# A change to a kernel

A Trainium2 kernel in Tile for eight cores. Each change is traced through the code before it is run; then its result is given, and at the end why.

## The inputs

From the reference program:

~~~python
D_MODEL = 2048
BATCH = 1
SEQ = 256
DEPTH = 2
N_A_LAYERS = DEPTH // 2
N_B_LAYERS = DEPTH - N_A_LAYERS
CONV_WIDTH = 31
CONV_DIM = D_MODEL
HEAD_DIM = 128
N_HEADS = D_MODEL // HEAD_DIM
ATTN_DIM = N_HEADS * HEAD_DIM
DILATED_GROUPS = ((128, 1), (512, 4), (2048, 16))
N_GROUPS = len(DILATED_GROUPS)
BLOCK = 128
N_BUCKETS = 32
MAX_EXACT = N_BUCKETS // 2
MAX_DISTANCE = 2048
EPS = 1e-6
kernel_name = "yoco_conformer_dilated_hybrid"
_drawn_inputs = setup_float32
def setup_float32(seed: int = 0) -> dict:
    key = jax.random.key(0)
    ks = jax.random.split(key, 16)
    f32 = jnp.float32
    D, E = D_MODEL, CONV_DIM
    nrm = lambda k, shape, scale: jax.random.normal(k, shape, f32) * scale
    return {
        "x": nrm(ks[0], (BATCH, SEQ, D), 1.0),
        "a_norm": 1.0 + nrm(ks[1], (N_A_LAYERS, D), 0.02),
        "a_w_in": nrm(ks[2], (N_A_LAYERS, D, 3 * E), D ** -0.5),
        "a_conv_w": nrm(ks[3], (N_A_LAYERS, CONV_WIDTH, E), CONV_WIDTH ** -0.5),
        "a_conv_b": nrm(ks[4], (N_A_LAYERS, E), 0.02),
        "a_ln_g": 1.0 + nrm(ks[5], (N_A_LAYERS, E), 0.02),
        "a_ln_b": nrm(ks[6], (N_A_LAYERS, E), 0.02),
        "a_w_out": nrm(ks[7], (N_A_LAYERS, E, D), E ** -0.5),
        "kv_norm": 1.0 + nrm(ks[8], (D,), 0.02),
        "w_kv": nrm(ks[9], (D, 2 * N_GROUPS * ATTN_DIM), D ** -0.5),
        "b_norm": 1.0 + nrm(ks[10], (N_B_LAYERS, D), 0.02),
        "b_w_in": nrm(ks[11], (N_B_LAYERS, D, (N_GROUPS + 1) * ATTN_DIM), D ** -0.5),
        "b_w_out": nrm(ks[12], (N_B_LAYERS, ATTN_DIM, D), ATTN_DIM ** -0.5),
        "rel_bias": nrm(ks[13], (N_BUCKETS, N_HEADS), 0.2),
        "final_norm": 1.0 + nrm(ks[14], (D,), 0.02),
    }
def setup_float32(seed=0):
    import zlib
    import numpy as np
    out = dict(_drawn_inputs(seed))
    spreads = {}
    factors = {'a_norm': 5.271,
     'a_conv_b': 3.67,
     'a_ln_g': 6.616,
     'a_ln_b': 7.917,
     'kv_norm': 8.0,
     'b_norm': 8.0,
     'rel_bias': 3.376,
     'final_norm': 2.785}
    for name, (base, spread) in spreads.items():
        noise = np.random.default_rng([zlib.crc32(name.encode()), seed]).standard_normal(out[name].shape)
        drawn = base * np.exp(spread * noise) if base else spread * noise
        out[name] = __import__('jax').numpy.asarray(drawn.astype(out[name].dtype))
    for name, factor in factors.items():
        out[name] = (out[name] * factor).astype(out[name].dtype)
    return out
def setup_inputs():
    return {k: jnp.asarray(v).astype(jnp.bfloat16) for k, v in setup_float32(0).items()}
~~~

## The kernel

This version passes the check below. Parts that the changes do not touch are left out, as marked.

~~~python
import math
import ml_dtypes
import numpy as np
from concourse import bass, mybir
BF = mybir.dt.bfloat16
HF = mybir.dt.float16
F32 = mybir.dt.float32
ACT = mybir.ActivationFunctionType
ALU = mybir.AluOpType
AX = mybir.AxisListType
ENG = mybir.EngineType
D = 2048
S = 256
KT = 16
TAPS = 31
PAD = TAPS - 1
EPS = 1e-6
HD = 128
NG = 3
NEG = -1.0e30
GROUP = [list(range(8))]
ALL = ("core_a", "core_b", "hbm")
# ... lines 23 to 35 left out
def _bucket(d):
    if d < 16:
        return d
    v = np.float32(math.log(d / 16.0) / math.log(2048 / 16) * 16)
    return min(16 + int(v), 31)
def _tables():
    onehot = np.zeros((32, 384), np.float32)
    mask = np.zeros((2, NG, 384), np.float32)
    for x in range(384):
        d = 255 - x
        if d >= 0:
            onehot[_bucket(d), x] = 1.0
        for g, (win, dil) in enumerate(((128, 1), (512, 4), (2048, 16))):
            ok = d >= 0 and d % dil == 0 and d // dil <= win // dil
            mask[:, g, x] = 0.0 if ok else NEG
    return onehot, mask
def kernel(tc, ins, outs):
# ... lines 53 to 57 left out
    with (
        tc.tile_pool(name="cst", bufs=1) as cst,
        tc.tile_pool(name="wts", bufs=8) as wts,
        tc.tile_pool(name="act", bufs=1) as sb,
        tc.tile_pool(name="tmp", bufs=2) as tmp,
        tc.tile_pool(name="drm", bufs=1, space=bass.MemoryType.DRAM) as drm,
        tc.tile_pool(name="ps", bufs=3, space=bass.MemoryType.PSUM) as ps,
        tc.tile_pool(name="psb", bufs=2, space=bass.MemoryType.PSUM) as psb,
        tc.tile_pool(name="pso", bufs=1, space=bass.MemoryType.PSUM) as pso,
    ):
        st_all = sb.tile([8, 2, 256], F32, name="st_all")
        y_all = sb.tile([128, 2, 8, 2, 128], HF, name="y_all")
        ss_all = sb.tile([8, 2, 128], F32, name="ss_all")
        xk_all = sb.tile([128, 2, 8, 2, 128], HF, name="xk_all")
        xb_all = sb.tile([128, 2, 8, 2, 128], HF, name="xb_all")
        o_all = y_all
        f_all = xk_all[:].rearrange("p h r c f -> p h r (c f)").bitcast(BF)
        fs_all = sb.tile([128, 2, 8, 1], F32, name="fs_all")
# ... lines 76 to 82 left out
        ):
            sems = list(cc.sems)
            def bcast(out_ap, in_ap, pattern):
                sem = sems.pop(0)
                inc = cc.remote_dma_broadcast_einops(out_ap, in_ap, remote_sem=sem, repeat=pattern)
                trig = cc.last_trigger
                cc.wait_inc(sem, inc, acquire=[out_ap])
                return trig
            def after(inst, dep):
                tc.add_manual_dep(
                    inst.ins,
                    dep.ins.name,
                    mybir.DependencyInfo(mybir.DependencyClass.Sync, mybir.DependencyReason.DATA),
                    reason="dma pacing",
                )
            nc.scalar.preload_act_table_set("natural_log_exp_and_others")
            x_d = ins["x"].rearrange("o (t p) d -> p (o t) d", p=128)
            xin = [tmp.tile([128, D], BF, tag="xs", bufs=3, name="xin%d" % h) for h in range(2)]
            for q in range(2):
                nc.sync.dma_start(out=xin[0][:, q * 1024:(q + 1) * 1024], in_=x_d[:, 0, q * 1024:(q + 1) * 1024])
            rows_p = cst.tile([16, 128], BF, name="rows_p")
            nc.vector.memset(rows_p[:], 0.0)
            rows = cst.tile([16, 128], BF, name="rows")
            rows_c = cst.tile([64, 128], BF, name="rows_c")
            nc.sync.dma_start(out=rows[0:16, :], in_=ins["a_norm"][0, :].rearrange("(k p) -> k p", p=128))
            nc.sync.dma_start(out=rows_c[0:31, :], in_=ins["a_conv_w"][0, :, 0:128])
            nc.sync.dma_start(out=rows_c[31:62, :], in_=ins["a_conv_w"][0, :, 128:256])
            pid = nc.sync.partition_id()
            def wload(name, view, parts=2, dep=None):
                t = wts.tile([128, KT, 256], BF, tag="w", name=name)
                v = view.rearrange("(k p) e -> p k e", p=128)
                n = KT // parts
                for i in range(parts):
                    di = nc.sync.dma_start(out=t[:, i * n:(i + 1) * n, :], in_=v[:, i * n:(i + 1) * n, :])
                    if dep is not None:
                        after(di, dep)
                return t
            def colsl(w, part):
                return w[:, bass.ds(pid * 256 + part * D, 256)]
            a_w = ins["a_w_in"][0]
            w_b = wload("w_b", colsl(a_w, 1))
            for q in range(2):
                nc.sync.dma_start(out=xin[1][:, q * 1024:(q + 1) * 1024], in_=x_d[:, 1, q * 1024:(q + 1) * 1024])
            w_a = wload("w_a", colsl(a_w, 0))
            for i, nm in enumerate(("a_conv_b", "a_ln_g", "a_ln_b", "kv_norm", "b_norm")):
                v = ins[nm][0, :] if nm != "kv_norm" else ins[nm][:]
                nc.sync.dma_start(out=rows_p[2 * i:2 + 2 * i, :], in_=v.rearrange("(k p) -> k p", p=128))
            w_z = wload("w_z", colsl(a_w, 2))
            g = nc.gpsimd
            idf = cst.tile([128, 128], F32, name="idf")
            g.memset(idf[:], 1.0)
            g.affine_select(
                out=idf[:], in_=idf[:], compare_op=ALU.is_equal, fill=0.0, base=0, pattern=[[-1, 128]], channel_multiplier=1
            )
            idb = cst.tile([128, 128], BF, name="idb")
            g.tensor_copy(idb[:], idf[:])
            xr = sb.tile([128, 2, 256], BF, name="xr")
            nc.sync.dma_start(out=xr[:], in_=ins["x"][:, :, bass.ds(pid * 256, 256)].rearrange("o (t p) d -> p (o t) d", p=128))
            oh = cst.tile([32, 384], BF, name="oh")
            nc.sync.dma_start(out=oh[:], in_=oh_d[:, :])
            rb = cst.tile([32, 2], BF, name="rb")
            nc.sync.dma_start(out=rb[:], in_=ins["rel_bias"][:, :])
            mk = cst.tile([2 * NG, 384], F32, name="mk")
            nc.sync.dma_start(out=mk[:], in_=mask_d.rearrange("a b f -> (a b) f"))
            gf = cst.tile([128, 256], BF, name="gf")
            nc.sync.dma_start(out=gf[:], in_=ins["final_norm"][:].partition_broadcast(128))
            jrev = cst.tile([128, 128], BF, name="jrev")
            nc.sync.dma_start(out=jrev[:], in_=jrev_d[:, :])
            w_oa = wload("w_oa", ins["a_w_out"][0])
            wz_t = cst.tile([128, 512], BF, name="wz_t")
            nc.vector.memset(wz_t[:], 0.0)
            epsb = cst.tile([128, 1], F32, name="epsb")
            nc.vector.memset(epsb[:], EPS)
            mean_c = cst.tile([128, 1], BF, name="mean_c")
            nc.vector.memset(mean_c[:], 1.0 / D)
            mean_h = cst.tile([128, 1], HF, name="mean_h")
            nc.vector.memset(mean_h[:], 1.0 / D)
            ones8 = cst.tile([8, 128], F32, name="ones8")
            nc.vector.memset(ones8[:], 1.0)
            onesf = cst.tile([128, 128], F32, name="onesf")
            nc.vector.memset(onesf[:], 1.0)
            sc_bc = sb.tile([128, 2, 256], F32, name="sc_bc")
            sci_tok = sb.tile([128, 2], F32, name="sci_tok")
            pw = pso.tile([128, 512], F32, tag="po", name="pw")
            for i in range(9):
                nc.tensor.matmul(pw[:], wz_t[:, 0:128], wz_t[:], start=True, stop=True)
            def rstd_from(out, ms, tmp_tile):
                nc.scalar.activation(tmp_tile, ms, ACT.Ln, bias=epsb[:], scale=1.0)
                nc.scalar.activation(out, tmp_tile, ACT.Exp, scale=-0.5)
            def sg1(e, in_, **kw):
                nc.scalar.activation(e, in_, ACT.Exp, scale=-1.0, **kw)
            def sg2(e):
                nc.vector.tensor_scalar(e, e, 1e18, 1.0, ALU.min, ALU.add)
            def sg3(e):
                nc.scalar.activation(e, e, ACT.Ln)
                nc.scalar.activation(e, e, ACT.Exp, scale=-1.0)
            def sigmoid(e, in_):
                sg1(e, in_)
                sg2(e)
                sg3(e)
            prm_a = cst.tile([128, 96], F32, name="prm_a")
            prm = cst.tile([128, 16], F32, name="prm")
            hT = sb.tile([128, 2, KT, 128], HF, tag="hT", name="hT")
            scs = []
            rss = []
            def x_norm(h):
                ssa = tmp.tile([128, 4], F32, tag="ssa", name="ssa")
                for q in range(4):
                    cs = slice(q * 512, (q + 1) * 512)
                    sq = tmp.tile([128, 512], BF, tag="sqj%d" % (q % 2), name="sq")
                    if q % 2 == 0:
                        nc.scalar.activation(
                            sq[:], xin[h][:, cs], ACT.Square, scale=D ** -0.5, accum_out=ssa[:, q:q + 1]
                        )
                    else:
                        nc.vector.scalar_tensor_tensor(
                            sq[:], xin[h][:, cs], 1.0 / D, xin[h][:, cs], ALU.mult, ALU.mult, accum_out=ssa[:, q:q + 1]
                        )
                ss = tmp.tile([128, 1], F32, tag="ss", name="ss")
                nc.vector.reduce_sum(ss[:], ssa[:], axis=AX.X)
                rs = tmp.tile([128, 1], F32, tag="rs", name="rs")
                rstd_from(rs[:], ss[:], ss[:])
                dd = tmp.tile([128, 2, 128], BF, tag="dd", name="dd")
                nc.vector.tensor_scalar(dd[:, 0, :], idf[:], rs[:], None, ALU.mult)
                nc.vector.scalar_tensor_tensor(dd[:, 1, :], idf[:], rs[:], dd[:, 0, :], ALU.mult, ALU.subtract)
                rss.append(rs)
                return dd
            def x_scale(h):
                rs = rss[h]
                sc = tmp.tile([128, 2], F32, tag="sc", name="sc")
                nc.vector.tensor_scalar(sc[:, 0:1], rs[:], 1.0, None, ALU.min)
                nc.vector.reciprocal(sc[:, 1:2], sc[:, 0:1])
                nc.vector.tensor_copy(sci_tok[:, h:h + 1], sc[:, 1:2])
                scs.append(sc)
            def x_tr(h, dd):
                for q in range(4):
                    pt = ps.tile([128, 4, 128], F32, tag="pj", name="pt")
                    for j in range(4):
                        k = q * 4 + j
                        for i in range(2):
                            nc.tensor.matmul(
                                pt[:, j, :], xin[h][:, k * 128:(k + 1) * 128], dd[:, i, :], start=(i == 0), stop=(i == 1)
                            )
                    if q == 1:
                        for j in range(4):
                            k = q * 4 + j
                            nc.scalar.mul(hT[:, h, k, :], pt[:, j, :], prm_a[:, k:k + 1])
                    else:
                        nc.vector.tensor_tensor(
                            hT[:, h, q * 4:q * 4 + 4, :],
                            pt[:],
                            prm_a[:, q * 4:q * 4 + 4].unsqueeze(2).to_broadcast([128, 4, 128]),
                            ALU.mult,
                        )
            dg = cst.tile([128, 2, TAPS, 128], BF, name="dg")
            pa = ps.tile([128, 512], BF, tag="pj", name="pa")
            nc.tensor.transpose(pa[:, 0:16], rows[0:16, :], idb[0:16, 0:16])
            nc.tensor.transpose(pa[:, 32:94], rows_c[0:62, :], idb[0:62, 0:62])
            dd0 = x_norm(0)
            nc.scalar.copy(prm_a[:, 32:94], pa[:, 32:94])
            nc.scalar.copy(prm_a[:, 0:16], pa[:, 0:16])
            for ct in range(2):
                g.affine_select(
                    out=dg[:, ct],
                    in_=prm_a[:, 32 + 31 * ct:63 + 31 * ct].unsqueeze(2).to_broadcast([128, TAPS, 128]),
                    compare_op=ALU.is_equal,
                    fill=0.0,
                    base=0,
                    pattern=[[0, TAPS], [-1, 128]],
                    channel_multiplier=1,
                )
            x_tr(0, dd0)
            x_scale(0)
            u = sb.tile([128, 2, PAD + S], HF, name="u")
            nc.vector.memset(u[:, :, 0:PAD], 0.0)
            szA = sb.tile([128, 2, S], F32, name="szA")
            def newA():
                return ps.tile([128, 2, 128], F32, tag="pj", name="pA")
            def projA(p, w, h, cts=(0, 1)):
                for ct in cts:
                    for k in range(KT):
                        nc.tensor.matmul(
                            p[:, ct, :], w[:, k, ct * 128:(ct + 1) * 128], hT[:, h, k, :], start=(k == 0), stop=(k == KT - 1)
                        )
            def newE():
                return tmp.tile([128, 2, 128], F32, tag="eb", bufs=3, name="e")
            def u_mul(h, p, sg):
                nc.vector.tensor_tensor(u[:, :, PAD + h * 128:PAD + (h + 1) * 128], p[:], sg[:], ALU.mult)
            def z_mul(h, p, sg):
                nc.vector.tensor_tensor(szA[:, :, h * 128:(h + 1) * 128], p[:], sg[:], ALU.mult)
            c_sb = sb.tile([128, 2, 2, 128], HF, name="c_sb")
            csq = sb.tile([128, 2, 2, 128], BF, name="csq")
# ... lines 275 to 281 left out
            def params():
                pr = ps.tile([128, 512], BF, tag="pj", name="pr")
                nc.tensor.transpose(pr[:, 0:16], rows_p[:], idb[0:16, 0:16])
                nc.vector.tensor_copy(prm[:], pr[:, 0:16])
                nc.vector.tensor_scalar(prm[:, 10:12], prm[:, 4:6], -1.0, None, ALU.mult)
            def conv(h, cts=(0, 1)):
                for ct in cts:
                    p = ps.tile([128, 512], F32, tag="pj", name="pc")
                    for i in range(TAPS):
                        nc.tensor.matmul(
                            p[:, 0:128],
                            dg[:, ct, i, :],
                            u[:, ct, h * 128 + i:h * 128 + i + 128],
                            start=(i == 0),
                            stop=(i == TAPS - 1),
                        )
                    nc.vector.tensor_scalar(c_sb[:, h, ct, :], p[:, 0:128], cb(ct), None, ALU.add)
                    nc.scalar.activation(csq[:, h, ct, :], p[:, 0:128], ACT.Square, bias=cb(ct))
            def stats(h):
                p = pso.tile([128, 512], F32, tag="po", name="pst")
                for ct in range(2):
                    nc.tensor.matmul(p[0:1, 0:128], mean_h[:], c_sb[:, h, ct, :], start=(ct == 0), stop=(ct == 1))
                for ct in range(2):
                    nc.tensor.matmul(p[0:1, 128:256], mean_c[:], csq[:, h, ct, :], start=(ct == 0), stop=(ct == 1))
                st = tmp.tile([1, 256], F32, tag="st", name="st")
                nc.scalar.copy(st[:], p[0:1, 0:256])
                trig["e1%d" % h] = bcast(st_all[:, h, :], st[:], "R p f -> S (R p) f")
            def ln_mm(h):
                p = pso.tile([128, 2, 128], F32, tag="po", name="pl")
                nc.tensor.matmul(p[:].rearrange("p a b -> p (a b)"), ones8[:], st_all[:, h, :], start=True, stop=True)
                return p
            def ln_rs(h, p):
                d = tmp.tile([128, 2, 128], F32, tag="d", name="d")
                va = tmp.tile([128, 128], F32, tag="va", name="va")
                mu = tmp.tile([128, 128], F32, tag="m2", name="mu")
                nc.vector.tensor_copy(mu[:], p[:, 0, :])
                nc.vector.tensor_tensor(va[:], mu[:], p[:, 0, :], ALU.mult)
                nc.vector.tensor_tensor(va[:], p[:, 1, :], va[:], ALU.subtract)
                nc.vector.tensor_scalar(va[:], va[:], 0.0, None, ALU.max)
                rstd_from(va[:], va[:], va[:])
                nc.vector.tensor_tensor(
                    d[:], c_sb[:, h, :, :], mu[:].unsqueeze(1).to_broadcast([128, 2, 128]), ALU.subtract
                )
                return d, va
            def ln_x(h, d, va, e):
                for ct in range(2):
                    nc.vector.scalar_tensor_tensor(d[:, ct, :], d[:, ct, :], lg(ct), va[:], ALU.mult, ALU.mult)
                    sg1(e[:, ct, :], d[:, ct, :], bias=nlb(ct))
            def ln_q(h, d, q):
                for ct in range(2):
                    nc.vector.scalar_tensor_tensor(
                        q[:, ct, :], d[:, ct, :], lb(ct), szA[:, ct, h * 128:(h + 1) * 128], ALU.add, ALU.mult
                    )
            def ln_y(h, q, e):
                y = tmp.tile([128, 2, 128], HF, tag="y", name="y")
                for ct in range(2):
                    nc.vector.tensor_tensor(y[:, ct, :], q[:, ct, :], e[:, ct, :], ALU.mult)
                    trig["e2%d" % h] = bcast(y_all[:, h, :, ct, :], y[:, ct, :], "R p f -> S p R f")
            x1T = sb.tile([128, 2, S], F32, name="x1T")
            xres = sb.tile([128, 2, S], F32, name="xres")
            bsrc = sb.tile([128, 2, 2, 128], HF, name="bsrc")
            def prep_s(h):
                dsc = tmp.tile([128, 2, 128], F32, tag="d", name="dsc")
                for i in range(2):
                    nc.vector.tensor_scalar(dsc[:, i, :], idf[:], scs[h][:, i:i + 1], None, ALU.mult)
                p = ps.tile([128, 512], F32, tag="pj", name="psc")
                nc.tensor.matmul(p[:, 0:256], onesf[:], dsc[:].rearrange("p a b -> p (a b)"), start=True, stop=True)
                nc.scalar.copy(sc_bc[:, h, :], p[:, 0:256])
            def prep_x(h):
                pt = ps.tile([128, 4, 128], BF, tag="pj", name="pt")
                for ct in range(2):
                    nc.tensor.transpose(pt[:, ct, :], xr[:, h, ct * 128:(ct + 1) * 128], idb[:])
                nc.vector.tensor_copy(xres[:, :, h * 128:(h + 1) * 128], pt[:, 0:2, :])
            KORD = list(range(0, KT, 2)) + list(range(1, KT, 2))
            def outA(h, ct, sq):
                hs = slice(h * 128, (h + 1) * 128)
                p = ps.tile([128, 512], F32, tag="pj", name="pO")
                for k in KORD:
                    nc.tensor.matmul(
                        p[:, 0:128],
                        w_oa[:, k, ct * 128:(ct + 1) * 128],
                        y_all[:, h, k // 2, k % 2, :],
                        start=(k == KORD[0]),
                        stop=(k == KORD[-1]),
                    )
                ksrc = tmp.tile([128, 128], HF, tag="ksrc", name="ksrc")
                nc.vector.tensor_tensor(x1T[:, ct, hs], p[:, 0:128], xres[:, ct, hs], ALU.add)
                nc.vector.scalar_tensor_tensor(
                    ksrc[:], x1T[:, ct, hs], gk(ct), sc_bc[:, h, 0:128], ALU.mult, ALU.mult
                )
                trig["e3%d" % h] = bcast(xk_all[:, h, :, ct, :], ksrc[:], "R p f -> S p R f")
                nc.scalar.activation(sq[:, ct, :], x1T[:, ct, hs], ACT.Square)
            def bsrc_e3b(h):
                hs = slice(h * 128, (h + 1) * 128)
                for ct in range(2):
                    nc.vector.scalar_tensor_tensor(
                        bsrc[:, h, ct, :], x1T[:, ct, hs], gb(ct), sc_bc[:, h, 0:128], ALU.mult, ALU.mult
                    )
                trig["e3b%d" % h] = bcast(xb_all[:, h], bsrc[:, h], "R p c f -> S p R c f")
            def ssx(h, sq):
                p = pso.tile([128, 512], F32, tag="po", name="pss")
                for ct in range(2):
                    nc.tensor.matmul(p[0:1, 0:128], mean_c[:], sq[:, ct, :], start=(ct == 0), stop=(ct == 1))
                st = tmp.tile([1, 128], F32, tag="st3", name="st3")
                nc.scalar.copy(st[:], p[0:1, 0:128])
                trig["e3s%d" % h] = bcast(ss_all[:, h, :], st[:], "R p f -> S (R p) f")
            rbc = sb.tile([128, S], F32, name="rbc")
            rtok = sb.tile([128, 2], F32, name="rtok")
            def rstdB(h):
                p = pso.tile([128, 512], F32, tag="po", name="pr")
                nc.tensor.matmul(p[:, 0:128], ones8[:], ss_all[:, h, :], start=True, stop=True)
                nc.tensor.matmul(p[:, 128:129], ss_all[:, h, :], ones8[:, 0:1], start=True, stop=True)
                l1 = tmp.tile([128, 129], F32, tag="l1", name="l1")
                rstd_from(l1[:], p[:, 0:129], l1[:])
                nc.vector.tensor_tensor(rtok[:, h:h + 1], l1[:, 128:129], sci_tok[:, h:h + 1], ALU.mult)
                nc.vector.tensor_tensor(rbc[:, h * 128:(h + 1) * 128], l1[:, 0:128], sc_bc[:, h, 128:256], ALU.mult)
            v_sb = sb.tile([128, 2, NG, 256], BF, name="v_sb")
            def mmV(gi, h):
                p = ps.tile([128, 512], F32, tag="pj", name="pV")
                for k in KORD:
                    nc.tensor.matmul(
                        p[:, 0:256], xk_all[:, h, k // 2, k % 2, :], w_v[gi][:, k, :], start=(k == KORD[0]), stop=(k == KORD[-1])
                    )
                return p
            def evV(gi, h, p):
                nc.scalar.mul(v_sb[:, h, gi, :], p[:, 0:256], rtok[:, h:h + 1])
            def projT(w, src, hd):
                p = ps.tile([128, 512], F32, tag="pj", name="pT")
                for k in KORD:
                    nc.tensor.matmul(
                        p[:, 0:256],
                        w[:, k, hd * 128:(hd + 1) * 128],
                        src[:, :, k // 2, k % 2, :],
                        start=(k == KORD[0]),
                        stop=(k == KORD[-1]),
                    )
                return p
            brev = []
            def bias_tiles():
                rb3 = cst.tile([32, 2, NG], BF, name="rb3")
                nc.vector.tensor_copy(rb3[:], rb[:].unsqueeze(2).to_broadcast([32, 2, NG]))
                pb = pso.tile([128, 512], F32, tag="po", name="pb")
                nc.tensor.matmul(pb[0:2 * NG, 0:384], rb3[:].rearrange("p a b -> p (a b)"), oh[:], start=True, stop=True)
                brow = cst.tile([2 * NG, 384], BF, name="brow")
                nc.vector.tensor_tensor(brow[:], mk[:], pb[0:2 * NG, 0:384], ALU.add)
                bd = drm.tile([2 * NG, 384], BF, name="bd")
                g.dma_start(out=bd[:], in_=brow[:])
                return bd
            def bias_load(bd, dep):
                for t in range(2):
                    n = 128 * (t + 1)
                    bt = cst.tile([128, 2, NG, n], BF, name="brev%d" % t)
                    src = bass.AP(bd[:].tensor, bd[:].offset + 128 * (1 - t), [[1, 128], [384, 6], [1, n]])
                    bi = g.dma_start(out=bt[:].rearrange("p a b f -> p (a b) f"), in_=src)
                    after(bi, dep)
                    brev.append(bt)
            def mmK(hd, h):
                p = ps.tile([128, 512], F32, tag="pj", name="pK")
                for k in KORD:
                    nc.tensor.matmul(
                        p[:, 0:128],
                        w_k[0][:, k, hd * 128:(hd + 1) * 128],
                        xk_all[:, h, k // 2, k % 2, :],
                        start=(k == KORD[0]),
                        stop=(k == KORD[-1]),
                    )
                return p
            def evK(hd, h, p):
                hs = slice(h * 128, (h + 1) * 128)
                nc.vector.tensor_tensor(kT[:, hd, 0, hs], p[:, 0:128], rbc[:, hs], ALU.mult)
            w_kv = ins["w_kv"]
            b_w = ins["b_w_in"][0]
            w_v = [None] * NG
            w_k = [None] * NG
            w_v[0] = wload("w_v0", colsl(w_kv, 1))
            p_b0 = newA()
            projA(p_b0, w_b, 0)
            dd1 = x_norm(1)
            e_b0 = newE()
            sigmoid(e_b0[:], p_b0[:])
            p_a0 = newA()
            projA(p_a0, w_a, 0)
            x_scale(1)
            u_mul(0, p_a0, e_b0)
            x_tr(1, dd1)
            params()
            prep_s(0)
            conv(0, (0,))
            prep_s(1)
            conv(0, (1,))
            p_z0 = newA()
            projA(p_z0, w_z, 0, (0,))
            stats(0)
            w_v[1] = wload("w_v1", colsl(w_kv, 3), dep=trig["e10"])
            projA(p_z0, w_z, 0, (1,))
            e_z0 = newE()
            sigmoid(e_z0[:], p_z0[:])
            p_b1 = newA()
            projA(p_b1, w_b, 1, (0,))
            z_mul(0, p_z0, e_z0)
            pl = ln_mm(0)
            d, va = ln_rs(0, pl)
            projA(p_b1, w_b, 1, (1,))
            e_b1 = newE()
            sg1(e_b1[:], p_b1[:])
            e_y = newE()
            ln_x(0, d, va, e_y)
            sg2(e_b1[:])
            sg3(e_b1[:])
            q = tmp.tile([128, 2, 128], F32, tag="q", name="q")
            for ct in range(2):
                sg2(e_y[:, ct, :])
                sg3(e_y[:, ct, :])
            ln_q(0, d, q)
            ln_y(0, q, e_y)
            w_v[2] = wload("w_v2", colsl(w_kv, 5), dep=trig["e20"])
            p_a1 = newA()
            projA(p_a1, w_a, 1)
            u_mul(1, p_a1, e_b1)
            prep_x(0)
            prep_x(1)
            bd = bias_tiles()
            conv(1)
            sq0 = tmp.tile([128, 2, 128], BF, tag="sqx", name="sqx")
            outA(0, 0, sq0)
            stats(1)
            outA(0, 1, sq0)
            bsrc_e3b(0)
            w_k[0] = wload("w_k0", colsl(w_kv, 0), dep=trig["e30"])
            p_z1 = newA()
            projA(p_z1, w_z, 1, (0,))
            pl = ln_mm(1)
            d, va = ln_rs(1, pl)
            projA(p_z1, w_z, 1, (1,))
            e_z1 = newE()
            sg1(e_z1[:], p_z1[:])
            e_y = newE()
            ln_x(1, d, va, e_y)
            sg2(e_z1[:])
            sg3(e_z1[:])
            q = tmp.tile([128, 2, 128], F32, tag="q", name="q")
            for ct in range(2):
                sg2(e_y[:, ct, :])
                sg3(e_y[:, ct, :])
            z_mul(1, p_z1, e_z1)
            ln_q(1, d, q)
            ln_y(1, q, e_y)
            w_k[1] = wload("w_k1", colsl(w_kv, 2), dep=trig["e21"])
            kqT = sb.tile([128, 2, 2, NG, S], HF, tag="hT", name="kqT")
            kT = kqT[:, 0]
            qT = kqT[:, 1]
            ssx(0, sq0)
            p = mmV(0, 0)
            rstdB(0)
            evV(0, 0, p)
            evV(1, 0, mmV(1, 0))
            p = mmV(2, 0)
            evV(2, 0, p)
            sq1 = tmp.tile([128, 2, 128], BF, tag="sqx", name="sqx")
            outA(1, 0, sq1)
            outA(1, 1, sq1)
            w_k[2] = wload("w_k2", colsl(w_kv, 4), dep=trig["e31"])
            p0 = mmK(0, 0)
            ssx(1, sq1)
            evK(0, 0, p0)
            p1 = mmK(1, 0)
            bsrc_e3b(1)
            evK(1, 0, p1)
            dep = trig["e3b1"]
            w_q = [wload("w_q%d" % gi, colsl(b_w, gi), dep=dep) for gi in range(NG)]
# ... lines 552 to 554 left out
            szB = sb.tile([128, 2, S], F32, name="szB")
            y2 = sb.tile([128, 2, 2, 128], HF, name="y2")
            def projK(gi, hd):
                p = projT(w_k[gi], xk_all, hd)
                nc.vector.tensor_tensor(kT[:, hd, gi, :], p[:, 0:256], rbc[:], ALU.mult)
            def projQ(gi, hd):
                p = projT(w_q[gi], xb_all, hd)
                nc.vector.scalar_tensor_tensor(qT[:, hd, gi, :], p[:, 0:256], HD ** -0.5, rbc[:], ALU.mult, ALU.mult)
            def projZ(hd):
                p = projT(w_zb, xb_all, hd)
                zz = tmp.tile([128, S], F32, tag="zz", name="zz")
                nc.vector.tensor_tensor(zz[:], p[:, 0:256], rbc[:], ALU.mult)
                e = tmp.tile([128, S], F32, tag="ez", name="ez")
                sigmoid(e[:], zz[:])
                nc.vector.tensor_tensor(szB[:, hd, :], zz[:], e[:], ALU.mult)
            def att_s(hd, t):
                n = 128 * (t + 1)
                s = psb.tile([128, 1024], F32, tag="big", name="s")
# ... lines 573 to 582 left out
                nm = tmp.tile([128, 1], F32, tag="nm", name="nm")
                nc.vector.reduce_max(nm[:], sv, axis=AX.X, negate=True)
                pe = tmp.tile([128, 768], BF, tag="pe", name="pe")
                den = tmp.tile([128, 1], F32, tag="den", name="den")
                nc.scalar.activation(pe[:, 0:NG * n], sv, ACT.Exp, bias=nm[:], accum_out=den[:])
                return pe, den
            def att_d(pe, den):
                rd = tmp.tile([128, 1], F32, tag="rd", name="rd")
                nc.vector.reciprocal(rd[:], den[:])
                dr = tmp.tile([128, 128], BF, tag="dr", name="dr")
                nc.vector.tensor_scalar(dr[:], idb[:], rd[:], None, ALU.mult)
                return pe, dr
            def att_t(t, pe, dr):
                nblk = NG * (t + 1)
                ptp = psb.tile([128, 2, 512], F32, tag="big", name="ptp")
                hb = (nblk + 1) // 2
                pts = tmp.tile([128, 2, 384], BF, tag="pts", name="pts")
# ... lines 600 to 609 left out
                return pts
            def att_o(hd, t, pts, po):
                nb = t + 1
                hb = (NG * nb + 1) // 2
                for b in range(NG * nb):
                    gi, kb = b // nb, b % nb
                    nc.tensor.matmul(
                        po[:, t * 128:(t + 1) * 128],
                        v_sb[:, kb, gi, hd * 128:(hd + 1) * 128],
                        pts[:, b // hb, (b % hb) * 128:(b % hb + 1) * 128],
                        start=(b == 0),
                        stop=(b == NG * nb - 1),
                    )
            def att_y(hd, t, po):
                ts = slice(t * 128, (t + 1) * 128)
                nc.vector.tensor_tensor(y2[:, t, hd, :], po[:, ts], szB[:, hd, ts], ALU.mult)
            def send_y(hd, t):
                bcast(o_all[:, t, :, hd, :], y2[:, t, hd, :], "R p f -> S p R f")
            x1r = sb.tile([128, 2, 256], F32, name="x1r")
            def x1tok(h):
                p = ps.tile([128, 512], F32, tag="pj", name="px")
                for ct in range(2):
                    nc.tensor.transpose(p[:, ct * 128:(ct + 1) * 128], x1T[:, ct, h * 128:(h + 1) * 128], idf[:])
                nc.scalar.copy(x1r[:, h, :], p[:, 0:256])
# ... lines 634 to 652 left out
            po = pso.tile([128, 512], F32, tag="po", name="po0")
# ... lines 654 to 669 left out
            zz = tmp.tile([128, S], F32, tag="zz", name="zz")
            nc.vector.tensor_tensor(zz[:], p[:, 0:256], rbc[:], ALU.mult)
            e = tmp.tile([128, S], F32, tag="ez", name="ez")
            sg1(e[:], zz[:])
            a11 = att_d(*a11)
            x2 = sb.tile([128, 2, 256], F32, name="x2")
            x2g = sb.tile([128, 2, 256], BF, name="x2g")
            fs = sb.tile([128, 2, 1], F32, name="fs")
            pf = [ps.tile([128, 512], F32, tag="pj", name="pF%d" % h) for h in range(2)]
            def outB(h, hd):
                for r in range(8):
                    nc.tensor.matmul(
                        pf[h][:, 0:256],
                        o_all[:, h, r, hd, :],
                        w_ob[:, 2 * r + hd, :],
                        start=(hd == 0 and r == 0),
                        stop=(hd == 1 and r == 7),
                    )
# ... lines 688 to 692 left out
            po = pso.tile([128, 512], F32, tag="po", name="po1")
# ... lines 694 to 702 left out
            for h in range(2):
                nc.vector.tensor_tensor(x2[:, h, :], pf[h][:, 0:256], x1r[:, h, :], ALU.add)
                jk = tmp.tile([128, 256], BF, tag="jk", name="jk")
# ... lines 706 to 710 left out
            for h in range(2):
                sf = tmp.tile([128, 1], F32, tag="sf", name="sf")
                nc.vector.reduce_sum(sf[:], fs_all[:, h, :, 0], axis=AX.X)
                rstd_from(sf[:], sf[:], sf[:])
                ot = tmp.tile([128, 8, 256], BF, tag="xs", bufs=3, name="ot")
# ... lines 716 to 718 left out
~~~

## The check

Each version is built for the chip and then run in the instruction-level simulator with its race detector on. The run must end, and the outputs must be finite and agree with the reference within bounds. A version can fail by a data race, a semaphore race, a deadlock, NaN or inf, wrong values, a read of memory that it has not written, or a refusal by the build. The simulator fills memory that was never written with NaN and refuses most reads of bytes that still belong to an earlier tile. Tile gives a tile its slot at its first write; tiles of one tag take their slots in the order in which the code first writes them, while other ready work may be reordered; a deadlock over slots is found when the kernel is built.

## Change 1, to the kernel above

~~~diff
--- before.py
+++ after.py
@@ -107,6 +107,8 @@
             nc.sync.dma_start(out=rows[0:16, :], in_=ins["a_norm"][0, :].rearrange("(k p) -> k p", p=128))
             nc.sync.dma_start(out=rows_c[0:31, :], in_=ins["a_conv_w"][0, :, 0:128])
             nc.sync.dma_start(out=rows_c[31:62, :], in_=ins["a_conv_w"][0, :, 128:256])
+            for q in range(2):
+                nc.sync.dma_start(out=xin[1][:, q * 1024:(q + 1) * 1024], in_=x_d[:, 1, q * 1024:(q + 1) * 1024])
             pid = nc.sync.partition_id()
             def wload(name, view, parts=2, dep=None):
                 t = wts.tile([128, KT, 256], BF, tag="w", name=name)
@@ -121,8 +123,6 @@
                 return w[:, bass.ds(pid * 256 + part * D, 256)]
             a_w = ins["a_w_in"][0]
             w_b = wload("w_b", colsl(a_w, 1))
-            for q in range(2):
-                nc.sync.dma_start(out=xin[1][:, q * 1024:(q + 1) * 1024], in_=x_d[:, 1, q * 1024:(q + 1) * 1024])
             w_a = wload("w_a", colsl(a_w, 0))
             for i, nm in enumerate(("a_conv_b", "a_ln_g", "a_ln_b", "kv_norm", "b_norm")):
                 v = ins[nm][0, :] if nm != "kv_norm" else ins[nm][:]
@@ -149,6 +149,8 @@
             jrev = cst.tile([128, 128], BF, name="jrev")
             nc.sync.dma_start(out=jrev[:], in_=jrev_d[:, :])
             w_oa = wload("w_oa", ins["a_w_out"][0])
+            idh = cst.tile([128, 128], HF, name="idh")
+            g.tensor_copy(idh[:], idf[:])
             wz_t = cst.tile([128, 512], BF, name="wz_t")
             nc.vector.memset(wz_t[:], 0.0)
             epsb = cst.tile([128, 1], F32, name="epsb")
@@ -185,27 +187,26 @@
             hT = sb.tile([128, 2, KT, 128], HF, tag="hT", name="hT")
             scs = []
             rss = []
-            def x_norm(h):
-                ssa = tmp.tile([128, 4], F32, tag="ssa", name="ssa")
-                for q in range(4):
-                    cs = slice(q * 512, (q + 1) * 512)
-                    sq = tmp.tile([128, 512], BF, tag="sqj%d" % (q % 2), name="sq")
-                    if q % 2 == 0:
-                        nc.scalar.activation(
-                            sq[:], xin[h][:, cs], ACT.Square, scale=D ** -0.5, accum_out=ssa[:, q:q + 1]
-                        )
-                    else:
-                        nc.vector.scalar_tensor_tensor(
-                            sq[:], xin[h][:, cs], 1.0 / D, xin[h][:, cs], ALU.mult, ALU.mult, accum_out=ssa[:, q:q + 1]
-                        )
+            def x_sq(h, ssa, q, on_act):
+                cs = slice(q * 512, (q + 1) * 512)
+                sq = tmp.tile([128, 512], BF, tag="sqj%d" % on_act, name="sq")
+                if on_act:
+                    nc.scalar.activation(sq[:], xin[h][:, cs], ACT.Square, scale=D ** -0.5, accum_out=ssa[:, q:q + 1])
+                else:
+                    nc.vector.scalar_tensor_tensor(
+                        sq[:], xin[h][:, cs], 1.0 / D, xin[h][:, cs], ALU.mult, ALU.mult, accum_out=ssa[:, q:q + 1]
+                    )
+            def x_rs(h, ssa):
                 ss = tmp.tile([128, 1], F32, tag="ss", name="ss")
                 nc.vector.reduce_sum(ss[:], ssa[:], axis=AX.X)
                 rs = tmp.tile([128, 1], F32, tag="rs", name="rs")
                 rstd_from(rs[:], ss[:], ss[:])
+                rss.append(rs)
+                return rs
+            def x_diag(rs):
                 dd = tmp.tile([128, 2, 128], BF, tag="dd", name="dd")
                 nc.vector.tensor_scalar(dd[:, 0, :], idf[:], rs[:], None, ALU.mult)
                 nc.vector.scalar_tensor_tensor(dd[:, 1, :], idf[:], rs[:], dd[:, 0, :], ALU.mult, ALU.subtract)
-                rss.append(rs)
                 return dd
             def x_scale(h):
                 rs = rss[h]
@@ -214,7 +215,19 @@
                 nc.vector.reciprocal(sc[:, 1:2], sc[:, 0:1])
                 nc.vector.tensor_copy(sci_tok[:, h:h + 1], sc[:, 1:2])
                 scs.append(sc)
-            def x_tr(h, dd):
+            def tr_evac(h, q, pt):
+                if q == 1:
+                    for j in range(4):
+                        k = q * 4 + j
+                        nc.scalar.mul(hT[:, h, k, :], pt[:, j, :], prm_a[:, k:k + 1])
+                else:
+                    nc.vector.tensor_tensor(
+                        hT[:, h, q * 4:q * 4 + 4, :],
+                        pt[:],
+                        prm_a[:, q * 4:q * 4 + 4].unsqueeze(2).to_broadcast([128, 4, 128]),
+                        ALU.mult,
+                    )
+            def x_tr_diag(h, dd):
                 for q in range(4):
                     pt = ps.tile([128, 4, 128], F32, tag="pj", name="pt")
                     for j in range(4):
@@ -223,24 +236,28 @@
                             nc.tensor.matmul(
                                 pt[:, j, :], xin[h][:, k * 128:(k + 1) * 128], dd[:, i, :], start=(i == 0), stop=(i == 1)
                             )
-                    if q == 1:
-                        for j in range(4):
-                            k = q * 4 + j
-                            nc.scalar.mul(hT[:, h, k, :], pt[:, j, :], prm_a[:, k:k + 1])
-                    else:
-                        nc.vector.tensor_tensor(
-                            hT[:, h, q * 4:q * 4 + 4, :],
-                            pt[:],
-                            prm_a[:, q * 4:q * 4 + 4].unsqueeze(2).to_broadcast([128, 4, 128]),
-                            ALU.mult,
-                        )
+                    tr_evac(h, q, pt)
+            def x_tr(h, xs):
+                for q in range(4):
+                    pt = ps.tile([128, 4, 128], HF, tag="pj", name="pt")
+                    for j in range(4):
+                        k = q * 4 + j
+                        nc.tensor.transpose(pt[:, j, :], xs[:, k * 128:(k + 1) * 128], idh[:])
+                    tr_evac(h, q, pt)
             dg = cst.tile([128, 2, TAPS, 128], BF, name="dg")
             pa = ps.tile([128, 512], BF, tag="pj", name="pa")
             nc.tensor.transpose(pa[:, 0:16], rows[0:16, :], idb[0:16, 0:16])
             nc.tensor.transpose(pa[:, 32:94], rows_c[0:62, :], idb[0:62, 0:62])
-            dd0 = x_norm(0)
+            ssa0 = tmp.tile([128, 4], F32, tag="ssa", name="ssa")
+            for q in range(4):
+                x_sq(0, ssa0, q, 1 - q % 2)
+            rs0 = x_rs(0, ssa0)
+            dd0 = x_diag(rs0)
             nc.scalar.copy(prm_a[:, 32:94], pa[:, 32:94])
             nc.scalar.copy(prm_a[:, 0:16], pa[:, 0:16])
+            ssa1 = tmp.tile([128, 4], F32, tag="ssa", name="ssa")
+            x_sq(1, ssa1, 0, 1)
+            x_sq(1, ssa1, 1, 1)
             for ct in range(2):
                 g.affine_select(
                     out=dg[:, ct],
@@ -251,8 +268,9 @@
                     pattern=[[0, TAPS], [-1, 128]],
                     channel_multiplier=1,
                 )
-            x_tr(0, dd0)
-            x_scale(0)
+            x_tr_diag(0, dd0)
+            x_sq(1, ssa1, 2, 1)
+            x_sq(1, ssa1, 3, 0)
             u = sb.tile([128, 2, PAD + S], HF, name="u")
             nc.vector.memset(u[:, :, 0:PAD], 0.0)
             szA = sb.tile([128, 2, S], F32, name="szA")
@@ -303,6 +321,8 @@
                     nc.tensor.matmul(p[0:1, 0:128], mean_h[:], c_sb[:, h, ct, :], start=(ct == 0), stop=(ct == 1))
                 for ct in range(2):
                     nc.tensor.matmul(p[0:1, 128:256], mean_c[:], csq[:, h, ct, :], start=(ct == 0), stop=(ct == 1))
+                return p
+            def stats_send(h, p):
                 st = tmp.tile([1, 256], F32, tag="st", name="st")
                 nc.scalar.copy(st[:], p[0:1, 0:256])
                 trig["e1%d" % h] = bcast(st_all[:, h, :], st[:], "R p f -> S (R p) f")
@@ -313,14 +333,12 @@
             def ln_rs(h, p):
                 d = tmp.tile([128, 2, 128], F32, tag="d", name="d")
                 va = tmp.tile([128, 128], F32, tag="va", name="va")
-                mu = tmp.tile([128, 128], F32, tag="m2", name="mu")
-                nc.vector.tensor_copy(mu[:], p[:, 0, :])
-                nc.vector.tensor_tensor(va[:], mu[:], p[:, 0, :], ALU.mult)
+                nc.scalar.activation(va[:], p[:, 0, :], ACT.Square)
                 nc.vector.tensor_tensor(va[:], p[:, 1, :], va[:], ALU.subtract)
                 nc.vector.tensor_scalar(va[:], va[:], 0.0, None, ALU.max)
                 rstd_from(va[:], va[:], va[:])
                 nc.vector.tensor_tensor(
-                    d[:], c_sb[:, h, :, :], mu[:].unsqueeze(1).to_broadcast([128, 2, 128]), ALU.subtract
+                    d[:], c_sb[:, h, :, :], p[:, 0:1, :].to_broadcast([128, 2, 128]), ALU.subtract
                 )
                 return d, va
             def ln_x(h, d, va, e):
@@ -340,10 +358,12 @@
             x1T = sb.tile([128, 2, S], F32, name="x1T")
             xres = sb.tile([128, 2, S], F32, name="xres")
             bsrc = sb.tile([128, 2, 2, 128], HF, name="bsrc")
-            def prep_s(h):
-                dsc = tmp.tile([128, 2, 128], F32, tag="d", name="dsc")
+            def prep_d(h):
+                dsc = tmp.tile([128, 2, 128], F32, tag="dsc", name="dsc")
                 for i in range(2):
                     nc.vector.tensor_scalar(dsc[:, i, :], idf[:], scs[h][:, i:i + 1], None, ALU.mult)
+                return dsc
+            def prep_s(h, dsc):
                 p = ps.tile([128, 512], F32, tag="pj", name="psc")
                 nc.tensor.matmul(p[:, 0:256], onesf[:], dsc[:].rearrange("p a b -> p (a b)"), start=True, stop=True)
                 nc.scalar.copy(sc_bc[:, h, :], p[:, 0:256])
@@ -353,8 +373,7 @@
                     nc.tensor.transpose(pt[:, ct, :], xr[:, h, ct * 128:(ct + 1) * 128], idb[:])
                 nc.vector.tensor_copy(xres[:, :, h * 128:(h + 1) * 128], pt[:, 0:2, :])
             KORD = list(range(0, KT, 2)) + list(range(1, KT, 2))
-            def outA(h, ct, sq):
-                hs = slice(h * 128, (h + 1) * 128)
+            def outA(h, ct):
                 p = ps.tile([128, 512], F32, tag="pj", name="pO")
                 for k in KORD:
                     nc.tensor.matmul(
@@ -364,6 +383,9 @@
                         start=(k == KORD[0]),
                         stop=(k == KORD[-1]),
                     )
+                return p
+            def outA_ev(h, ct, p, sq):
+                hs = slice(h * 128, (h + 1) * 128)
                 ksrc = tmp.tile([128, 128], HF, tag="ksrc", name="ksrc")
                 nc.vector.tensor_tensor(x1T[:, ct, hs], p[:, 0:128], xres[:, ct, hs], ALU.add)
                 nc.vector.scalar_tensor_tensor(
@@ -417,15 +439,17 @@
                     )
                 return p
             brev = []
-            def bias_tiles():
+            def bias_rb():
                 rb3 = cst.tile([32, 2, NG], BF, name="rb3")
                 nc.vector.tensor_copy(rb3[:], rb[:].unsqueeze(2).to_broadcast([32, 2, NG]))
+                return rb3
+            def bias_tiles(rb3):
                 pb = pso.tile([128, 512], F32, tag="po", name="pb")
                 nc.tensor.matmul(pb[0:2 * NG, 0:384], rb3[:].rearrange("p a b -> p (a b)"), oh[:], start=True, stop=True)
                 brow = cst.tile([2 * NG, 384], BF, name="brow")
                 nc.vector.tensor_tensor(brow[:], mk[:], pb[0:2 * NG, 0:384], ALU.add)
                 bd = drm.tile([2 * NG, 384], BF, name="bd")
-                g.dma_start(out=bd[:], in_=brow[:])
+                nc.sync.dma_start(out=bd[:], in_=brow[:])
                 return bd
             def bias_load(bd, dep):
                 for t in range(2):
@@ -456,43 +480,52 @@
             w_v[0] = wload("w_v0", colsl(w_kv, 1))
             p_b0 = newA()
             projA(p_b0, w_b, 0)
-            dd1 = x_norm(1)
+            rs1 = x_rs(1, ssa1)
+            xs1 = tmp.tile([128, D], HF, tag="xs", bufs=3, name="xs")
             e_b0 = newE()
-            sigmoid(e_b0[:], p_b0[:])
+            sg1(e_b0[:], p_b0[:])
+            for q in range(4):
+                nc.vector.tensor_scalar(
+                    xs1[:, q * 512:(q + 1) * 512], xin[1][:, q * 512:(q + 1) * 512], rs1[:], None, ALU.mult
+                )
+            sg2(e_b0[:])
+            sg3(e_b0[:])
             p_a0 = newA()
             projA(p_a0, w_a, 0)
+            x_scale(0)
+            u_mul(0, p_a0, e_b0)
+            x_tr(1, xs1)
+            params()
             x_scale(1)
-            u_mul(0, p_a0, e_b0)
-            x_tr(1, dd1)
-            params()
-            prep_s(0)
-            conv(0, (0,))
-            prep_s(1)
-            conv(0, (1,))
+            dsc = [prep_d(0), prep_d(1)]
+            rb3 = bias_rb()
+            conv(0)
             p_z0 = newA()
             projA(p_z0, w_z, 0, (0,))
-            stats(0)
+            stats_send(0, stats(0))
             w_v[1] = wload("w_v1", colsl(w_kv, 3), dep=trig["e10"])
             projA(p_z0, w_z, 0, (1,))
             e_z0 = newE()
-            sigmoid(e_z0[:], p_z0[:])
+            sg1(e_z0[:], p_z0[:])
+            bd = bias_tiles(rb3)
+            pl = ln_mm(0)
             p_b1 = newA()
-            projA(p_b1, w_b, 1, (0,))
+            projA(p_b1, w_b, 1)
+            d, va = ln_rs(0, pl)
+            sg2(e_z0[:])
+            sg3(e_z0[:])
+            e_y = newE()
+            ln_x(0, d, va, e_y)
             z_mul(0, p_z0, e_z0)
-            pl = ln_mm(0)
-            d, va = ln_rs(0, pl)
-            projA(p_b1, w_b, 1, (1,))
+            q = tmp.tile([128, 2, 128], F32, tag="q", name="q")
             e_b1 = newE()
             sg1(e_b1[:], p_b1[:])
-            e_y = newE()
-            ln_x(0, d, va, e_y)
-            sg2(e_b1[:])
-            sg3(e_b1[:])
-            q = tmp.tile([128, 2, 128], F32, tag="q", name="q")
             for ct in range(2):
                 sg2(e_y[:, ct, :])
                 sg3(e_y[:, ct, :])
             ln_q(0, d, q)
+            sg2(e_b1[:])
+            sg3(e_b1[:])
             ln_y(0, q, e_y)
             w_v[2] = wload("w_v2", colsl(w_kv, 5), dep=trig["e20"])
             p_a1 = newA()
@@ -500,24 +533,29 @@
             u_mul(1, p_a1, e_b1)
             prep_x(0)
             prep_x(1)
-            bd = bias_tiles()
+            prep_s(0, dsc[0])
+            prep_s(1, dsc[1])
             conv(1)
             sq0 = tmp.tile([128, 2, 128], BF, tag="sqx", name="sqx")
-            outA(0, 0, sq0)
-            stats(1)
-            outA(0, 1, sq0)
+            p0 = outA(0, 0)
+            ps1 = stats(1)
+            p1 = outA(0, 1)
+            stats_send(1, ps1)
+            outA_ev(0, 0, p0, sq0)
+            p_z1 = newA()
+            projA(p_z1, w_z, 1, (0,))
+            outA_ev(0, 1, p1, sq0)
+            pl = ln_mm(1)
+            projA(p_z1, w_z, 1, (1,))
+            ssx(0, sq0)
+            d, va = ln_rs(1, pl)
             bsrc_e3b(0)
             w_k[0] = wload("w_k0", colsl(w_kv, 0), dep=trig["e30"])
-            p_z1 = newA()
-            projA(p_z1, w_z, 1, (0,))
-            pl = ln_mm(1)
-            d, va = ln_rs(1, pl)
-            projA(p_z1, w_z, 1, (1,))
             e_z1 = newE()
             sg1(e_z1[:], p_z1[:])
             e_y = newE()
+            sg2(e_z1[:])
             ln_x(1, d, va, e_y)
-            sg2(e_z1[:])
             sg3(e_z1[:])
             q = tmp.tile([128, 2, 128], F32, tag="q", name="q")
             for ct in range(2):
@@ -530,7 +568,6 @@
             kqT = sb.tile([128, 2, 2, NG, S], HF, tag="hT", name="kqT")
             kT = kqT[:, 0]
             qT = kqT[:, 1]
-            ssx(0, sq0)
             p = mmV(0, 0)
             rstdB(0)
             evV(0, 0, p)
@@ -538,8 +575,8 @@
             p = mmV(2, 0)
             evV(2, 0, p)
             sq1 = tmp.tile([128, 2, 128], BF, tag="sqx", name="sqx")
-            outA(1, 0, sq1)
-            outA(1, 1, sq1)
+            outA_ev(1, 0, outA(1, 0), sq1)
+            outA_ev(1, 1, outA(1, 1), sq1)
             w_k[2] = wload("w_k2", colsl(w_kv, 4), dep=trig["e31"])
             p0 = mmK(0, 0)
             ssx(1, sq1)
~~~

### Trace

1. Hunks in order.
 - `xin[1]` loads move ahead of `w_b`.
 - `idh`, an fp16 identity, is added.
 - `x_norm` splits into `x_sq`, `x_rs`, `x_diag`, and the `sqj` tags are now keyed by engine.
 - `tr_evac` is factored out; `x_tr` becomes an fp16 transpose through tag `pj`.
 - `ssa1` squares are issued early.
 - `stats` splits into `stats` and `stats_send`.
 - `ln_rs` drops `mu` and reads PSUM tile `p` (tag `po`) longer.
 - `prep_d` gets its own tag `dsc`; `outA` splits.
 - `bias_tiles` takes `rb3` and stores `bd` from `nc.sync`.
 - The main sequence is reordered: `xs1` takes the third `xs` slot, the `eb` order changes, and `ssx(0)` now sits between `ln_mm(1)` and `ln_rs(1)`.

2. `xin[1]` loads: both halves are still written, 0:1024 and 1024:2048. The weight slots keep their order `w_b`, `w_a`, `w_z`, `w_oa`, `w_v0`. Nothing reads `xin[1]` before the tracked load.

3. `x_sq`: for half 0, q=0..3 gives on_act = 1,0,1,0. For half 1 the calls pass 1,1,1,0. All four columns of each `ssa` are written before `x_rs` reduces them. Tag `ssa` holds two tiles. `sqj1` takes five writes in two slots and none is read afterwards, so slots recycle freely. Both squares scale by 1/D, as `scale=D ** -0.5` is squared.

4. List order: `rss.append(rs)` runs in `x_rs(0)`, then in `x_rs(1)`. `x_scale(0)` comes after both and takes `rss[0]`, which is `rs0`. Tag `rs` has two slots, so `rs0` survives. `scs` receives half 0 and then half 1, and `prep_d(0)`, `prep_d(1)` follow both.

5. Half 1 transpose. `xs1` is 128x2048 fp16, 4096 bytes, in tag `xs` with bufs=3: `xin0`, `xin1`, `xs1`. Four `tensor_scalar` calls cover columns 0, 512, 1024, 1536 onward, before `x_tr(1, xs1)`. Would the 2-byte PSUM writes be misplaced? The Trainium skill's PSUM page says a 2-byte PE transpose writes aligned words correctly for unit step, even length and 4-byte starts. Here j gives byte starts 0, 256, 512, 768 with 128 elements each, so every word is a full pair. It also clears the bank's bits but accumulates nothing, and nothing accumulates in that tile. Input, identity and output are all fp16. `tr_evac` reads fp16 PSUM from ACT for q=1 and from DVE otherwise, with one PSUM input and `prm_a` in SBUF. Since `xs1` already carries rs, hT = x·rs·a_norm as before; the fp16 rounding is finer than bf16.

6. `idh` is written by `g.tensor_copy(idh[:], idf[:])`, after the fill of `idf`, in SBUF on both sides. PE reads it later through a tracked tile.

7. `ln_rs`: `va = Square(p[:,0,:])` on ACT, then `va = p[:,1,:] - va`. Does any vector operation take two PSUM inputs? The first has `p[:,1,:]` and SBUF `va`. The subtract has `c_sb` and `p[:, 0:1, :].to_broadcast([128, 2, 128])`, one PSUM operand with step 0 over the size-1 dimension. The values equal the former `mu` exactly. ACT and DVE both read this bank; Tile orders same-bank pairs of different engines, so no collision follows. Square lies in the active set.

8. PSUM tag `po`, one slot. New order: `pw`, `pst0`, `pb`, `pl0`, `pst1`, `pl1`, `pss0`, then `rstdB`. `pst0` is copied by `stats_send` before `pb`. `pb` is read by the `brow` add before `pl0`. `pl0` is read in `ln_rs(0)` before `pst1`. `ps1 = stats(1)` is copied by `stats_send(1, ps1)` before `ln_mm(1)`.

9. The inversion: `pl = ln_mm(1)`, then `ssx(0, sq0)` writes a new `po` tile, and only afterwards `ln_rs(1, pl)` reads `pl1`. Is this a cycle? `pss0`'s first matmul waits for the release of `pl1`, which needs the ACT Square, the DVE variance subtract and the DVE mean subtract. These need `pl1`, `c_sb` and slots of `d` and `va`. `d` has two slots, now used only by d0 and d1, since `dsc` left the tag; `va` likewise. None needs `pss0`, `st3` or `ss_all`. The ACT copy of `pss0` precedes the Square in code, but it is not ready while the Square is, and ready work may be reordered. `pl1` needs e11 from all cores, and e11 is sent before e3s0 everywhere. No PE instruction between is needed for the release: PE may stand at the `ssx` matmul while ACT and DVE drain `pl1`. The cycle does not close, provided ACT is not held in code order.

10. PSUM tag `pj`, three slots. The widest place is `p0`, `p1`, `p_z1`. `p0` is read by `outA_ev(0, 0, ...)` before `p_z1` is written, and `p1` right after the first half of `p_z1`. Live tiles stay within three. Earlier, `p_z0` and `p_b1` make two. The ct=1 group of `p_z1` clears bits only; the finished ct=0 data stays.

11. Tag `eb`, three slots: `e_b0`, `e_z0`, `e_y`, `e_b1`, `e_z1`, `e_y`. `e_b1` is the fourth and waits for `u_mul(0)`, already earlier. `e_z1` waits for `z_mul(0)`, and the second `e_y` for `ln_y(0)`. `z_mul(0)` follows `sg3(e_z0)` and precedes `ln_q(0)`, which reads `szA`. `u_mul(1)` follows `sg3(e_b1)`.

12. `sc_bc`: `prep_s(0, dsc[0])` and `prep_s(1, dsc[1])` run before `conv(1)`, hence before `outA_ev` reads `sc_bc[:, h, 0:128]`. Tag `dsc` has two slots for two tiles. `xres` is written by `prep_x` before that too. `params()` precedes `conv(0)`, so the bias columns exist. `sq0` has ct=0 and ct=1 written before `ssx(0)`.

13. `bd` store from sync: fp32 sum already in bf16 `brow`, so no cast is asked of HWDGE. The store follows `w_v1` on sync, whose manual dependency is `trig["e10"]`, issued before; no loop arises. `bias_load` reads `bd` from gpsimd through a raw `bass.AP` on the tile's own tensor. Is write before read ordered? The Trainium skill's DMA page says no queue orders such DMAs, only the completion semaphore, so the earlier same-queue placement was no guarantee. The AP names `bd[:].tensor`, which dependency tracking can match; the call itself is in left-out lines 552 to 554. A small doubt remains.

14. Broadcasts: each call pops a fresh semaphore and the count is unchanged: one for e1, two for e2, two for e3, one each for e3s and e3b per half. All cores run the same trace, so the new order agrees everywhere. `w_k[0]` takes `trig["e30"]` after both ct sends. Reuse of `y_all` as `o_all` still stands behind every core's e30 and e31, sent after its `outA` reads.

15. Weight slots: eight tiles run to `w_k0`. `w_k1` needs `w_b`, last read in `projA(p_b1, ...)`; `w_k2` needs `w_a`. Both reads precede. SBUF growth is 2048 + 256 - 1024 = 1280 bytes per partition.

16. No fault is found on the printed lines. The riskiest new access is the `pss0` write in the single `po` slot ahead of `ln_rs(1)`; it is closed because `ln_rs(1)` depends on nothing from `ssx(0)` and its `d` and `va` slots are free. Next is the cross-queue `bd` read, closed by the tracked tensor. The forecast is a pass, with deadlock as the leading alternative.

Verdict before the run: it passes the check (chance of passing: 81 in 100).

### Result

The version deadlocked.

~~~text
concourse.bass_interp.DeadlockException: Deadlock detected!
Tile pss_831 (needed by I-832, InstMatmult from kernel.py::406) is waiting for a slot of tag 'po' of pool 'pso' (bufs=1); all of that tag's slots are held by pl_813.
If the tiles on a line above must be live at the same time, raise bufs= for their tag or give some of them another tag.
Core 0, ins I-833, InstMatmult from kernel.py::406 deadlocked waiting for instruction I-832, InstMatmult from kernel.py::406 to start in instruction I-833
Core 0, ins I-835, InstTensorCopy from kernel.py::408 deadlocked waiting for instruction I-833, InstMatmult from kernel.py::406 to complete in instruction I-835
Core 0, ins I-836, InstRemoteDMABroadcastHostgenTriggerAnt from kernel.py::87 deadlocked waiting for instruction I-835, InstTensorCopy from kernel.py::408 to complete in instruction I-836
Core 0, ins I-837, InstRemoteWaitInc from kernel.py::89 deadlocked waiting for instruction I-836, InstRemoteDMABroadcastHostgenTriggerAnt from kernel.py::87 to complete in instruction I-837
Core 0, ins I-840, InstActivation from kernel.py::336 deadlocked waiting for instruction I-835, InstTensorCopy from kernel.py::408 to start in instruction I-840
Core 0, ins I-841, InstTensorTensor from kernel.py::337 deadlocked waiting for instruction I-840, InstActivation from kernel.py::336 to complete in instruction I-841
Core 0, ins I-842, InstTensorScalarPtr from kernel.py::338 deadlocked waiting for instruction I-841, InstTensorTensor from kernel.py::337 to complete in instruction I-842
Core 0, ins I-843, InstActivation from kernel.py::172 deadlocked waiting for instruction I-842, InstTensorScalarPtr from kernel.py::338 to complete in instruction I-843
Core 0, ins I-843, InstActivation from kernel.py::172 deadlocked waiting for instruction I-840, InstActivation from kernel.py::336 to start in instruction I-843
Core 0, ins I-844, InstActivation from kernels/tile
~~~

## Trying a fix

Step 9 met this inversion but let it go, provided ACT is not held in code order. The message shows that ACT is held. `pss_831` waits for the only `po` slot, held by `pl_813`. I-832 and I-833 are the `ssx(0, sq0)` matmuls. I-835 is its copy to `st`. I-840 is the Square in `ln_rs(1, pl)`, which waits for I-835 to start. I-841 needs the Square's result. So `pl` is never released: the copy needs `pss`, `pss` needs the slot, and the slot needs readers that stand behind the copy. The change put `ssx(0, sq0)` ahead of `ln_rs(1, pl)`. A repair has to place every read of `pl` first. Swapping the two calls does so without another PSUM bank. The other printed `po` tiles are read before the next is written.

~~~diff
--- before.py
+++ after.py
@@ -548,6 +548,6 @@
             pl = ln_mm(1)
             projA(p_z1, w_z, 1, (1,))
+            d, va = ln_rs(1, pl)
             ssx(0, sq0)
-            d, va = ln_rs(1, pl)
             bsrc_e3b(0)
             w_k[0] = wload("w_k0", colsl(w_kv, 0), dep=trig["e30"])
~~~

With all reads of `pl` traced first, `pss` waits only for the Square and two subtracts, and those need `e11`, which every core sends earlier. `sq0` is complete and `rstdB(0)` still follows. No space is added and the number of broadcasts stays the same. What remains is what the deadlock could have hidden: the `bd` store now on sync, the fp16 transpose, and slot orders in left-out lines. None shows a fault in the printed code, so a pass is likely. Chance of passing: 87 in 100.

The patched version passed the check.

The run confirms that the swap removes the ring for the check; the patched version was not run on a chip. It cures the fault and gives up only the issue of `ssx(0, sq0)` ahead of `ln_rs(1, pl)`. Moving `pss` to the two-slot pool `psb` was another place to mend, since the eight banks leave `po` no second slot. So "A repair has to place every read of `pl` first" is too strict. "The other printed `po` tiles are read" is false of `pw`, which no printed line reads.

## Why change 1 failed

One `po` slot passes on only after the old tile's last use, and readers that share an engine may keep code order. The one `po` slot is in the code, and that `pl_813` still held it is in the message; the second half is in the message too, where ScalarE kept the copy ahead of the Square. The starting kernel also had `pss` in `po`, but called `ssx(0, sq0)` after `ln_y(1, q, e_y)`, when `ln_rs(1, pl)` had already been issued.

On a chip. The build stops while the instructions are being ordered, so no program exists and nothing reaches a chip.

The trace in hindsight. Step 9 reached the exact place and closed it wrongly. It wrote that the copy "is not ready while the Square is, and ready work may be reordered", then "The cycle does not close, provided ACT is not held in code order". That proviso was assumed. Permission to reorder is no promise that a later reader overtakes a blocked copy.

The diff created both halves of the risk: it moved `ssx(0, sq0)` up, and it replaced the VectorE `mu` copy with a ScalarE Square of `pl`. The old body also used ScalarE, in `rstd_from`, but on `va` and not on `pl`.

Step 16 then called the place closed because "`ln_rs(1)` depends on nothing from `ssx(0)`", which counts data dependencies and leaves out engine order. Recounted, the slot order of step 8, the `eb` order of step 11 and the 1280 bytes of step 15 hold. The patched version keeps the Square and the single `po` slot and changes only the order of the two calls, so removing the inversion was enough.

To carry over. When a change writes a new tile before the last uses of the tile whose slot it takes, list every instruction that waits for the new tile, its first write included. If one of them stands ahead of a use of the old tile on one engine whose order the kernel fixes (as with `tc.manual_schedule`), or of work that such a use needs, count that queue order as an edge of the cycle and do not rely on the scheduler to swap them.
